# Hybrid layer: gated RWKV recurrence and block attention with output projections

A Trainium2 kernel in Tile, and a series of changes to it. Each change is traced through the code, then its result is given.

The kernel transposes `x` on PE, folds the norm weight in, and works through a list of `jobs`, each covering half of one weight load. ACT and DVE split each half into `hi` and `lo` F32R parts, and PE accumulates three matmul passes into PSUM tiles, nearly all from `pm`, which a `post` function, or `done` for `w_out`, evacuates at the end of a chunk. After every job `pump` advances generators that hold the RWKV recurrence, the 32-row block inverses and the attention, and these take their PSUM tiles from the four `ps` slots. The first jobs run under `tc.manual_schedule` with ACT, DVE and PE in traced order; the generated semaphores order accesses to each tile throughout. `drain(mark)` finishes a named generator before a `post` or a chunk that depends on its results or reuses its tiles.

## The inputs

The reference program's inputs, by name, type and shape:

~~~text
x: float32 [1, 256, 2048]
norm_w: float32 [1, 2048]
w_in: float32 [1, 2048, 12416]
mu_r: float32 [1, 1024]
mu_k: float32 [1, 1024]
mu_v: float32 [1, 1024]
mu_w: float32 [1, 64]
mu_a: float32 [1, 64]
w0: float32 [1, 1024]
w_decay_up: float32 [1, 64, 1024]
a0: float32 [1, 1024]
w_iclr_up: float32 [1, 64, 1024]
k_k: float32 [1, 1024]
k_a: float32 [1, 1024]
r_k: float32 [1, 1024]
gn_w: float32 [1, 1024]
gn_b: float32 [1, 1024]
q_norm_w: float32 [1, 64]
k_norm_w: float32 [1, 64]
w_proj_rwkv: float32 [1, 1024, 2048]
w_proj_moba: float32 [1, 1024, 2048]
w_out: float32 [1, 2048, 2048]
~~~

## The kernel

This version passes the check below.

~~~python
import math
from contextlib import ExitStack
import concourse.bass as bass
import concourse.tile as tile
from concourse import mybir
from concourse.masks import make_identity
from concourse._compat import with_exitstack
F32 = mybir.dt.float32
F32R = mybir.dt.float32r
BF16 = mybir.dt.bfloat16
U8 = mybir.dt.uint8
AF = mybir.ActivationFunctionType
ALU = mybir.AluOpType
AX = mybir.AxisListType
P = 128
D = 2048
S = 256
KT = D // P
IN_COLS = 12416
GN_EPS = 64e-5
RMS_EPS = 1e-6
LAM = math.exp(-0.5)
C_R, C_K, C_V, C_ZA, C_WD = 0, 1024, 2048, 3072, 4096
C_Q, C_KQ, C_VQ, C_ZB = 4224, 5248, 6272, 7296
C_GA, C_GB = 8320, 10368
PV_NORM, PV_MUR, PV_MUK, PV_MUV, PV_W0, PV_A0 = 0, 16, 24, 32, 40, 48
PV_KK, PV_KA, PV_RK, PV_GW, PV_GB = 56, 64, 72, 80, 88
PV_MUWA, PV_QN, PV_KN, PV_N = 96, 97, 98, 99
@with_exitstack
def tile_hybrid_block(ctx: ExitStack, tc: tile.TileContext, x, pv, wdu, wau,
                      w_in, w_pr, w_pm, w_out, out):
    nc = tc.nc
    act, dve, pool, pe, sp = nc.scalar, nc.vector, nc.gpsimd, nc.tensor, nc.sync
    cp = ctx.enter_context(tc.tile_pool(name="cp", bufs=1))
    wp = ctx.enter_context(tc.tile_pool(name="wp", bufs=2))
    sb = ctx.enter_context(tc.tile_pool(name="sb", bufs=1))
    dp = ctx.enter_context(tc.tile_pool(name="dp", bufs=1, space=bass.MemoryType.DRAM))
    pm = ctx.enter_context(tc.tile_pool(name="pm", bufs=4, space=bass.MemoryType.PSUM))
    psd = ctx.enter_context(tc.tile_pool(name="psd", bufs=4, space=bass.MemoryType.PSUM))
    cnt = [0]
    def nm(s):
        cnt[0] += 1
        return f"{s}_{cnt[0]}"
    def T(tag, shape, dt=F32, bufs=1):
        return sb.tile(shape, dt, tag=tag, name=nm(tag), bufs=bufs)
    def PSM():
        return pm.tile([P, 512], F32, tag="pm", name=nm("pm"))
    def PSS():
        return psd.tile([P, 512], F32, tag="ps", name=nm("ps"))
    def C(name, shape, dt=F32):
        return cp.tile(shape, dt, tag=name, name=name)
    def f32(ap):
        return ap.bitcast(F32)
    xs = [[T(t, [P, 1024]) for t in row] for row in (("k", "cs"), ("a", "kk"))]
    def load_x(c0, c1):
        for t in range(2):
            sp.dma_start(xs[t][c0 // 1024][:, c0 % 1024:(c1 - 1) % 1024 + 1],
                         x[t * P:(t + 1) * P, c0:c1])
    load_x(0, 512)
    epsr = C("epsr", [P, 1])
    pool.memset(epsr, RMS_EPS)
    ident = C("ident", [P, P])
    make_identity(nc, ident)
    PV = C("pv", [P, PV_N])
    pool.dma_start(PV, pv)
    warm = C("warm", [P, 1])
    act.activation(warm, epsr, AF.Sqrt)
    epsg = C("epsg", [P, 1])
    pool.memset(epsg, GN_EPS)
    m2 = C("m2", [P, 2, 64], U8)
    mq = C("mq", [P, 2, P], U8)
    mtmp = T("LL1", [P, 3, P])
    mone = T("sg", [P, P])
    pool.memset(mone, 1.0)
    for i, (step, op) in enumerate(((1, ALU.is_gt), (1, ALU.is_ge), (-1, ALU.is_ge))):
        pool.affine_select(mtmp[:, i, :], mone, pattern=[[step, P]], compare_op=op, fill=0.0, base=0,
                           channel_multiplier=-step)
    for i in range(2):
        for p in range(2):
            sl = slice(64 * p, 64 * p + 64)
            dve.tensor_copy(m2[sl, i, :], mtmp[sl, i, sl])
    dve.tensor_copy(mq[:, 1, :], mtmp[:, 2, :])
    dve.tensor_copy(mq[:, 0, :], mone)
    bones = C("bones", [P, P], F32R)
    pool.memset(mone, 0.0)
    pool.memset(mone[0:64, 0:64], 1.0)
    pool.memset(mone[64:128, 64:128], 1.0)
    dve.tensor_copy(bones, mone)
    rst = C("rst", [P, 16, 65], BF16)
    pool.memset(rst, 1.0)
    pool.memset(rst[:, :, 0:1], 0.0)
    omu = C("omu", [P, 25])
    dve.tensor_scalar(omu[:, 0:24], PV[:, PV_MUR:PV_MUR + 24], -1.0, 1.0, ALU.mult, ALU.add)
    dve.tensor_scalar(omu[:, 24:25], PV[:, PV_MUWA:PV_MUWA + 1], -1.0, 1.0, ALU.mult, ALU.add)
    LL = [T(f"LL{p}", [P, 4, 4, 2, 64]) for p in range(2)]
    X64 = T("X64", [P, 16, 64])
    for ap in (LL[0], LL[1], X64):
        pool.memset(ap, 0.0)
    xh = C("xh", [P, KT, S], F32R)
    xl = C("xl", [P, KT, S], F32R)
    ssx = C("ssx", [P, 2, 2])
    rsx = C("rsx", [P, 2])
    rbc = C("rbc", [P, S])
    turned = {}
    def turn_x(*js):
        for j in js:
            turned[j] = pt = PSS()
            for t in range(2):
                for i in range(2):
                    k = 2 * j + i
                    pe.transpose(pt[:, i * S + t * P:i * S + (t + 1) * P],
                                 xs[t][k // 8][:, (k % 8) * P:(k % 8 + 1) * P], ident)
    def scale_hi(j, i):
        k = 2 * j + i
        act.activation(xh[:, k, :], turned[j][:, i * S:(i + 1) * S], AF.Identity,
                       scale=PV[:, PV_NORM + k:PV_NORM + k + 1])
    def scale_lo(j, i):
        k = 2 * j + i
        dve.scalar_tensor_tensor(xl[:, k, :], turned[j][:, i * S:(i + 1) * S],
                                 PV[:, PV_NORM + k:PV_NORM + k + 1], f32(xh[:, k, :]),
                                 ALU.mult, ALU.subtract)
    sqd = T("ep", [P, 1024])
    def square_x(t, hf):
        act.activation(sqd, xs[t][hf], AF.Square, accum_out=ssx[:, t, hf:hf + 1])
    def rms_x():
        dve.tensor_reduce(rsx, ssx, AX.X, ALU.add)
        act.activation(rsx, rsx, AF.Sqrt, bias=epsr, scale=1.0 / D)
        dve.reciprocal(rsx, rsx)
        pt = PSS()
        for t in range(2):
            pe.transpose(pt[:, t * P:(t + 1) * P], rsx[:, t:t + 1].to_broadcast([P, P]), ident)
        dve.tensor_copy(rbc, pt[:, 0:S])
    rbc2 = rbc.rearrange("p (o t) -> p o t", o=1).to_broadcast([P, 2, S])
    def normed(o, ps):
        dve.tensor_tensor(o.rearrange("p (f t) -> p f t", f=2), ps.rearrange("p (f t) -> p f t", f=2),
                          rbc2, ALU.mult)
    queue = []
    urgent = []
    done = set()
    def add_side(gen, mark=None):
        queue.append((gen, mark))
    def step(q):
        while q:
            gen, mark = q[0]
            try:
                next(gen)
                return
            except StopIteration:
                q.pop(0)
                if mark:
                    done.add(mark)
    def step_urgent():
        for gen in list(urgent):
            try:
                next(gen)
            except StopIteration:
                urgent.remove(gen)
    def pump():
        step_urgent()
        step(queue)
    def drain(mark=None):
        while (queue or urgent) and (mark is None or mark not in done):
            step_urgent()
            step(queue)
    jobs = []
    def split_hi(job, i=None):
        if not i:
            job["hi"] = wp.tile([P, 1024], F32R, tag="hi", name=nm("hi"), bufs=3)
            job["src"] = job["raw"][:, job["hf"] * 1024:(job["hf"] + 1) * 1024]
        c = slice(0, 1024) if i is None else slice(512 * i, 512 * i + 512)
        act.activation(job["hi"][:, c], job["src"][:, c], AF.Copy)
    def split_lo(job, i=None):
        if not i:
            job["lo"] = wp.tile([P, 1024], F32R, tag="lo", name=nm("lo"), bufs=3)
        c = slice(0, 1024) if i is None else slice(512 * i, 512 * i + 512)
        dve.tensor_tensor(job["lo"][:, c], job["src"][:, c], f32(job["hi"][:, c]), ALU.subtract)
    loads = []
    def emit_load(j):
        wsrc, r0, nk, c0, w = loads[j]["spec"]
        raw = wp.tile([P, 2048], F32, tag="raw", name=nm("raw"), bufs=2)
        loads[j]["raw"] = raw
        rv = raw.rearrange("p (k c) -> p k c", k=nk)
        cuts = (0, 1, 2, 4) if j == 0 else (0, 2, 4) if j < 3 else (0, nk)
        for ka, kb in zip(cuts, cuts[1:]):
            if j == 2 and ka:
                load_x(1536, 2048)
            sp.dma_start(rv[:, ka:kb, :],
                         wsrc[r0 + ka * P:r0 + kb * P, c0:c0 + w].rearrange("(k p) c -> p k c", p=P))
        if j < 2:
            load_x(*((512, 1024), (1024, 1536))[j])
    def chunk(wsrc, c0, w, kts, mm, post, pre=None, acc=None):
        nk = 2048 // w
        st = {}
        for b in range(kts // nk):
            ld = dict(spec=(wsrc, b * nk * P, nk, c0, w))
            loads.append(ld)
            for hf in range(2):
                jobs.append(dict(ld=len(loads) - 1, hf=hf, st=st, mm=mm, k0=b * nk + hf * nk // 2,
                                 nk=nk // 2, w=w, last=kts - 1, first=(b == 0 and hf == 0),
                                 end=(b == kts // nk - 1 and hf == 1), post=post, pre=pre))
    ordered = {mybir.EngineType.DVE, mybir.EngineType.Activation, mybir.EngineType.PE}
    def run_jobs(look):
        n = len(jobs)
        emitted = [0]
        def ensure(j):
            while emitted[0] <= j and emitted[0] < len(loads):
                emit_load(emitted[0])
                emitted[0] += 1
        def prep(i):
            jb = jobs[i]
            ensure(jb["ld"] + 1)
            jb["raw"] = loads[jb["ld"]]["raw"]
            if i >= KT // 2:
                split_hi(jb)
                split_lo(jb)
            elif i:
                split_hi(jb)
                scale_hi(i, 0)
                scale_hi(i, 1)
                split_lo(jb)
                scale_lo(i, 0)
                scale_lo(i, 1)
            else:
                for u in range(2):
                    split_hi(jb, u)
                    scale_hi(0, u)
                    split_lo(jb, u)
                    scale_lo(0, u)
        def run(i):
            jb = jobs[i]
            if jb["first"] and jb["pre"]:
                jb["pre"]()
            jb["mm"](jb)
            if jb["end"]:
                jb["post"](jb["st"])
            pump()
        wt = PSS()
        with tc.manual_schedule(engines=ordered):
            for _ in range(8):
                pe.transpose(wt[:, 0:P], ident, ident)
            for j, i, turns, sqs in ((None, 0, (0, 1), ()), (None, 1, (), ()), (0, 2, (2, 3), ()),
                                     (1, 3, (), ((0, 0), (1, 0))), (2, 4, (4, 5), ((0, 1), (1, 1))),
                                     (3, 5, (6, 7), ())):
                if j is not None:
                    run(j)
                turn_x(*turns)
                prep(i)
                for a in sqs:
                    square_x(*a)
        for i in range(6, n + look):
            if i < n:
                prep(i)
            if i == 6:
                rms_x()
            if i >= look:
                run(i - look)
    def mm_fm(mh, ml):
        def f(jb):
            st, w, nk = jb["st"], jb["w"], jb["nk"]
            nf = w // P
            if jb["first"]:
                st["ps"] = [PSM() for _ in range((nf + 1) // 2)]
            hi = jb["hi"].rearrange("p (k c) -> p k c", k=nk)
            lo = jb["lo"].rearrange("p (k c) -> p k c", k=nk)
            order = [(i, fi, (ps,)) for i, ps in ((0, 0), (0, 2), (0, 1), (1, 0), (1, 2), (1, 1)) for fi in range(nf)] if (
                jb is jobs[0]) else [(i, fi, (0, 1, 2)) for i in range(nk) for fi in range(nf)]
            for i, fi, passes in order:
                k = jb["k0"] + i
                o = st["ps"][fi // 2][:, (fi % 2) * S:(fi % 2 + 1) * S]
                cs = slice(fi * P, (fi + 1) * P)
                for ps in passes:
                    pe.matmul(o, (hi, hi, lo)[ps][:, i, cs], (mh, ml, mh)[ps](k),
                              start=(k == 0 and fi % 2 == 0 and ps == 0),
                              stop=(k == jb["last"] and ps == 2), skip_group_check=True)
        return f
    def mm_tm(sh, sl, cuts=((0, 0, 512), (1, 0, 512)), done=None):
        def f(jb):
            st, w, nk = jb["st"], jb["w"], jb["nk"]
            if jb["first"]:
                st["ps"] = [PSS() if i > 1 else PSM() for i in range(len(cuts))]
            hi = jb["hi"].rearrange("p (k c) -> p k c", k=nk)
            lo = jb["lo"].rearrange("p (k c) -> p k c", k=nk)
            order = [(i, q) for i in range(nk) for q in range(len(cuts))]
            for i, q in sorted(order, key=lambda e: e[1]) if jb is jobs[-1] else order:
                t, ca, cb = cuts[q]
                k = jb["k0"] + i
                o = st["ps"][q][:, 0:cb - ca]
                ts, cs, end = slice(t * P, (t + 1) * P), slice(ca, cb), k == jb["last"]
                pe.matmul(o, sh[:, k, ts], hi[:, i, cs], start=(k == 0), stop=False)
                pe.matmul(o, sh[:, k, ts], lo[:, i, cs], start=False, stop=False)
                pe.matmul(o, sl[:, k, ts], hi[:, i, cs], start=False, stop=end)
                if end and done:
                    done(o, t, ca, cb)
        return f
    fm_x = mm_fm(lambda k: xh[:, k, :], lambda k: xl[:, k, :])
    tm_x = mm_tm(xh, xl)
    R = [dict(), dict()]
    wa = C("wa", [P, S])
    xx = C("xx", [P, 4, S], F32R)
    def shift_post(key, tag, g, mu0, o0):
        def post(st):
            o = T(tag, [P, 4, S])
            for fi in range(4):
                if fi % 2 == 0:
                    tp = T("qsq", [P, 512])
                    normed(tp, st["ps"][fi // 2])
                ps = tp[:, (fi % 2) * S:(fi % 2 + 1) * S]
                col = 4 * g + fi
                act.activation(o[:, fi, :], ps, AF.Identity, scale=omu[:, o0 + col:o0 + col + 1])
                dve.scalar_tensor_tensor(o[:, fi, 1:S], ps[:, 0:S - 1],
                                         PV[:, mu0 + col:mu0 + col + 1], o[:, fi, 1:S],
                                         ALU.mult, ALU.add)
            R[g][key] = o
        return post
    def wa_post(st):
        ps = T("qsq", [P, S])
        dve.tensor_tensor(ps, st["ps"][0][:, 0:S], rbc, ALU.mult)
        act.activation(wa, ps, AF.Identity, scale=omu[:, 24:25])
        dve.scalar_tensor_tensor(wa[:, 1:S], ps[:, 0:S - 1], PV[:, PV_MUWA:PV_MUWA + 1],
                                 wa[:, 1:S], ALU.mult, ALU.add)
        act.activation(wa[0:64], wa[0:64], AF.Tanh)
        for i in range(2):
            src = wa[64 * i:64 * i + 64]
            for sl in (slice(0, 64), slice(64, 128)):
                act.activation(xx[sl, 2 * i, :], src, AF.Copy)
            for sl in (slice(0, 64), slice(64, 128)):
                dve.tensor_tensor(xx[sl, 2 * i + 1, :], src, f32(xx[64 * i:64 * i + 64, 2 * i, :]),
                                  ALU.subtract)
    def rsqrt_bc(n, eps_ap, scale):
        act.activation(n, n, AF.Sqrt, bias=eps_ap, scale=scale)
        dve.reciprocal(n, n)
    def head_sums(ps, parts, half):
        for i in range(2):
            fs = slice((2 * half + i) * S, (2 * half + i + 1) * S)
            for u in range(2):
                pe.matmul(ps[:, i * S:(i + 1) * S], bones, parts[u][:, fs], start=(u == 0),
                          stop=(u == 1))
    def rwkv_elem(g):
        r = R[g]
        lr = T("ep", [P, 2, 512])
        for i, src in enumerate((wdu, wau)):
            for sl in (slice(0, 64), slice(64, 128)):
                act.dma_start(lr[sl, i, :], src[:, g * 512:(g + 1) * 512])
        yield
        yield
        th = T("bk", [P, 2, 512], F32R)
        lw = T("lora", [P, 2, 512], F32R)
        act.activation(th[64:128], lr[64:128], AF.Copy)
        act.activation(lw[0:64], lr[0:64], AF.Copy)
        dve.tensor_tensor(lw[64:128], lr[64:128], f32(th[64:128]), ALU.subtract)
        yield
        sg = T("sg", [P, 4, 4, 65])
        a = T("a", [P, 4, S])
        pool.memset(sg[:, :, :, 0:1], 0.0)
        for half in range(2):
            pw, pa = PSS(), PSS()
            for i in range(2):
                fi = 2 * half + i
                col = 4 * g + fi
                fs = slice(fi * P, (fi + 1) * P)
                for j, ps in enumerate((pw, pa)):
                    o = ps[:, i * S:(i + 1) * S]
                    pe.matmul(o, lw[:, j, fs], xx[:, 2 * j, :], start=True, stop=False)
                    pe.matmul(o, lw[:, j, fs], xx[:, 2 * j + 1, :], start=False, stop=True)
                act.activation(sg[:, fi, :, 1:65],
                               pw[:, i * S:(i + 1) * S].rearrange("p (c t) -> p c t", c=4),
                               AF.Sigmoid, bias=PV[:, PV_W0 + col:PV_W0 + col + 1])
                act.activation(a[:, fi, :], pa[:, i * S:(i + 1) * S], AF.Sigmoid,
                               bias=PV[:, PV_A0 + col:PV_A0 + col + 1])
            yield
        cs = T("cs", [P, 16, 65])
        dve.tensor_tensor_scan(cs.rearrange("p a b -> p (a b)"), rst.rearrange("p a b -> p (a b)"),
                               sg.rearrange("p f c t -> p (f c t)"), 0.0, ALU.mult, ALU.add)
        yield
        cc = T("sg", [P, 16, 65])
        dve.tensor_tensor(cc, cs, cs[:, :, 32:33].to_broadcast([P, 16, 65]), ALU.subtract)
        yield
        ep = T("ep", [P, 4, 4, 65])
        em = T("cs", [P, 4, 4, 65])
        act.activation(ep.rearrange("p f c t -> p (f c) t"), cc, AF.Exp, scale=-LAM)
        act.activation(em.rearrange("p f c t -> p (f c) t"), cc, AF.Exp, scale=LAM)
        fac = T("fac", [P, 4, 3])
        dve.tensor_tensor(fac, ep[:, :, 0:3, 64], em[:, :, 1:4, 0], ALU.mult)
        r["fac"] = fac
        yield
        k = r["k"]
        kk = T("kk", [P, 4, S])
        sn = T("bk", [P, 2, 1024])
        sq = sn[:, 0, :].rearrange("p (f t) -> p f t", f=4)
        for fi in range(4):
            col = 4 * g + fi
            dve.tensor_scalar(kk[:, fi, :], k[:, fi, :], PV[:, PV_KK + col:PV_KK + col + 1], None,
                              ALU.mult)
        act.activation(sq, kk, AF.Square)
        yield
        sqv = sq.rearrange("p f t -> p (f t)")
        sqh, sql = (T(t, [P, 1024], F32R) for t in ("sg", "ar"))
        act.activation(sqh, sqv, AF.Copy)
        dve.tensor_tensor(sql, sqv, f32(sqh), ALU.subtract)
        yield
        for half in range(2):
            pn = PSS()
            head_sums(pn, (sqh, sql), half)
            n = sn[:, 1, 512 * half:512 * half + 512]
            act.activation(n, pn, AF.Sqrt)
            dve.tensor_scalar(n, n, 1e-12, None, ALU.max)
            v = kk[:, 2 * half:2 * half + 2, :].rearrange("p f t -> p (f t)")
            dve.reciprocal(n, n)
            dve.tensor_tensor(v, v, n, ALU.mult)
        yield
        ar = T("ar", [P, 4, 4, 2, 64])
        r["ar"], r["ep"] = ar, ep
        kk4 = kk.rearrange("p f (c t) -> p f c t", c=4)
        dve.tensor_tensor(ar[:, :, :, 0, :], kk4, ep[:, :, :, 0:64], ALU.mult)
        t1 = sq
        for fi in range(4):
            col = 4 * g + fi
            dve.tensor_scalar(t1[:, fi, :], a[:, fi, :], -1.0, PV[:, PV_KA + col:PV_KA + col + 1],
                              ALU.add, ALU.mult)
        yield
        dve.scalar_tensor_tensor(k, t1, 1.0, k, ALU.add, ALU.mult)
        yield
        dve.scalar_tensor_tensor(a, kk, -1.0, a, ALU.mult, ALU.mult)
        yield
        bk = T("bk", [P, 4, 4, 2, 64])
        r["bk"] = bk
        a4 = a.rearrange("p f (c t) -> p f c t", c=4)
        k4 = k.rearrange("p f (c t) -> p f c t", c=4)
        for p in range(2):
            sl = slice(64 * p, 64 * p + 64)
            dve.tensor_tensor(bk[sl, :, :, p, :], a4[sl], em[sl, :, :, 1:65], ALU.mult)
            pool.tensor_tensor(bk[sl, :, :, 1 - p, :], k4[sl], em[sl, :, :, 1:65], ALU.mult)
            yield
    def rwkv_r(g):
        r = R[g]
        rr, k, ep, ar, bk = r["r"], r["k"], r["ep"], r["ar"], r["bk"]
        dve.tensor_tensor(ar[:, :, :, 1, :], rr.rearrange("p f (c t) -> p f c t", c=4),
                          ep[:, :, :, 1:65], ALU.mult)
        yield
        for fi in range(4):
            col = 4 * g + fi
            dve.scalar_tensor_tensor(rr[:, fi, :], rr[:, fi, :], PV[:, PV_RK + col:PV_RK + col + 1],
                                     k[:, fi, :], ALU.mult, ALU.mult)
        yield
        rv = rr.rearrange("p f t -> p (f t)")
        rh, rl = T("a", [P, 1024], F32R), T("cs", [P, 1024], F32R)
        act.activation(rh, rv, AF.Copy)
        dve.tensor_tensor(rl, rv, f32(rh), ALU.subtract)
        r["rr"] = (rh, rl)
        yield
        for fi in range(4):
            pss = [PSS() for _ in range(2)]
            for c in range(4):
                for p in range(2):
                    sl = slice(64 * p, 64 * p + 64)
                    pe.matmul(pss[p][:, c * P:(c + 1) * P],
                              bk[sl, fi, c].rearrange("p a t -> p (a t)"),
                              ar[sl, fi, c].rearrange("p a t -> p (a t)"), start=True, stop=True)
            for p in range(2):
                dve.copy_predicated(
                    LL[p][:, fi].rearrange("p c a t -> p c (a t)"),
                    m2.rearrange("p a t -> p (a t)").rearrange("p (o t) -> p o t", o=1)
                    .to_broadcast([P, 4, P]),
                    pss[p].rearrange("p (c t) -> p c t", c=4))
            yield
        G = T("sg", [64, 32, 32])
        gd = dp.tile([4, 4, 4, 32, 32], F32, tag="gd", name=nm("gd"))
        for b in range(4):
            h = b % 2
            for fi in range(4):
                act.dma_start(gd[b, fi].rearrange("c s t -> s c t"),
                              LL[b // 2][32 * b:32 * b + 32, fi, :, 0, 32 * h:32 * h + 32])
        act.dma_start(G, gd.rearrange("b f c s t -> (b f c) s t"))
        Ti = T("kk", [64, 32, 32])
        pool.memset(Ti, 0.0)
        pool.memset(Ti.rearrange("p a b -> p (a b)")[:, 0:1024:33], 1.0)
        r["G"], r["Ti"] = G, Ti
    def inverse(g):
        r = R[g]
        G, Ti = r["G"], r["Ti"]
        for j in range(31):
            nt = 31 - j
            tmp = T("tmp", [64, 256], bufs=2)
            tv = tmp[:, 0:nt * (j + 1)].rearrange("p (t s) -> p t s", t=nt)
            gcol = G[:, j, j + 1:32].rearrange("p (t o) -> p t o", o=1)
            trow = Ti[:, j:j + 1, 0:j + 1]
            dve.tensor_tensor(tv, gcol.to_broadcast([64, nt, j + 1]),
                              trow.to_broadcast([64, nt, j + 1]), ALU.mult)
            dst = Ti[:, j + 1:32, 0:j + 1]
            dve.tensor_tensor(dst, dst, tv, ALU.add)
            if j % 2:
                yield
        td = dp.tile([4, 16, 32, 32], F32, tag="td", name=nm("td"))
        act.dma_start(td.rearrange("b h t s -> (b h) t s"), Ti)
        DB = T("cs", [P, 2, 16, 32])
        Dn = DB[:, 0]
        r["DB"] = DB
        for b in range(4):
            act.dma_start(Dn[32 * b:32 * b + 32], td[b].rearrange("h t s -> t h s"))
        for _ in range(5):
            yield
    def merge(g):
        r = R[g]
        Dn, BT = r["DB"][:, 0], r["DB"][:, 1]
        for b in range(4):
            dve.transpose(X64[32 * b:32 * b + 32, :, 32 * (b % 2):32 * (b % 2) + 32],
                          Dn[32 * b:32 * b + 32])
        yield
        pbt = [PSS() for _ in range(2)]
        for i in range(2):
            lo, hi = slice(64 * i, 64 * i + 32), slice(64 * i + 32, 64 * i + 64)
            for fi in range(4):
                for c in range(4):
                    hc = fi * 4 + c
                    pe.matmul(pbt[i][hi, hc * 32:hc * 32 + 32], LL[i][lo, fi, c, 0, 32:64],
                              Dn[lo, hc, :], start=True, stop=True)
            act.activation(BT[hi].rearrange("p a b -> p (a b)"), pbt[i][hi, :], AF.Copy)
        yield
        px = [PSS() for _ in range(2)]
        for i in range(2):
            lo, hi = slice(64 * i, 64 * i + 32), slice(64 * i + 32, 64 * i + 64)
            for hc in range(16):
                pe.matmul(px[i][lo, hc * 32:hc * 32 + 32], BT[hi, hc, :], X64[hi, hc, 32:64],
                          start=True, stop=True)
            act.activation(X64[lo, :, 32:64], px[i][lo, :].rearrange("p (a b) -> p a b", b=32),
                           AF.Copy)
        yield
    yaT = C("yaT", [P, 8, S])
    def rwkv_tr(g):
        r = R[g]
        v, bk, rr = r["v"], r["bk"], r["r"]
        UV = T("UV", [P, 4, 2, 4, 64])
        BK = T("BK", [P, 3, 512])
        r["UV"], r["BK"] = UV, BK
        pool.memset(UV[0:64, :, 0], 0.0)
        pool.memset(UV[64:128, :, 1], 0.0)
        for cp_ in range(2):
            ps = PSS()
            for fi in range(4):
                pe.transpose(ps[:, fi * P:(fi + 1) * P], v[:, fi, cp_ * P:(cp_ + 1) * P], ident)
            p4 = ps.rearrange("q (f p e) -> q f p e", f=4, p=2)
            for cc in range(2):
                sl = slice(64 * cc, 64 * cc + 64)
                for p in range(2):
                    so = slice(64 - 64 * p, 128 - 64 * p)
                    act.activation(UV[so, 2 * cp_ + cc, p], p4[sl, :, p, :], AF.Copy)
            yield
        for half in range(2):
            ps = PSS()
            fs = slice(2 * half, 2 * half + 2)
            head_sums(ps, r["rr"], half)
            ya = yaT[:, 4 * g + 2 * half:4 * g + 2 * half + 2, :]
            dve.tensor_tensor(ya.rearrange("p f t -> p (f t)"),
                              v[:, fs, :].rearrange("p f t -> p (f t)"), ps, ALU.mult)
            for i in range(2):
                col = 4 * g + 2 * half + i
                dve.tensor_scalar(ya[:, i, :], ya[:, i, :], PV[:, PV_GB + col:PV_GB + col + 1], None,
                                  ALU.add)
            yield
        for c in range(3):
            ps = PSS()
            for fi in range(4):
                pe.transpose(ps[:, fi * P:(fi + 1) * P],
                             bk[:, fi, c].rearrange("p a t -> p (a t)"), ident)
            act.activation(BK[:, c, :], ps, AF.Copy)
            yield
    def zipped(a, b):
        live = [a, b]
        while live:
            for x in list(live):
                try:
                    next(x)
                except StopIteration:
                    live.remove(x)
            if live:
                yield
    def rwkv_mid(g):
        yield
        yield from zipped(inverse(g), rwkv_tr(g))
        yield from merge(g)
    def chunk_sums(ps, c0, c, which, UV, ar, St):
        for fi in range(4):
            for p in range(2):
                pe.matmul(ps[64 * p:64 * p + 64, c0 + 64 * fi:c0 + 64 * fi + 64],
                          LL[p][:, fi, c, which, :], UV[:, c, p, fi, :], start=(fi == 0),
                          stop=(c == 0), skip_group_check=True)
        if c:
            for fi in range(4):
                for p in range(2):
                    sl = slice(64 * p, 64 * p + 64)
                    pe.matmul(ps[sl, c0 + 64 * fi:c0 + 64 * fi + 64], ar[sl, fi, c, which, :],
                              St[sl, fi, :], start=False, stop=True, skip_group_check=True)
    def rwkv_v(g):
        r = R[g]
        ar, UV, BK, fac = r["ar"], r["UV"], r["BK"], r["fac"]
        heads = [(p, fi, slice(64 * p, 64 * p + 64), slice(64 * fi, 64 * fi + 64))
                 for fi in range(4) for p in range(2)]
        St = None
        for c in range(4):
            ps = PSS()
            Zs = T("Zs", [P, 256])
            chunk_sums(ps, 0, c, 0, UV, ar, St)
            act.activation(Zs, ps[:, 0:256], AF.Copy)
            yield
            ps = PSS()
            for p, fi, sl, cols in heads:
                pe.matmul(ps[sl, cols], X64[sl, fi * 4 + c, :], Zs[sl, cols], start=True, stop=True)
            for p in range(2):
                sl = slice(64 * p, 64 * p + 64)
                act.activation(UV[sl, c, p], ps[sl, 0:256].rearrange("q (f e) -> q f e", f=4),
                               AF.Copy)
            yield
            nSt = None
            if c < 3:
                ps = PSS()
                for p, fi, sl, cols in heads:
                    pe.matmul(ps[sl, cols], BK[:, c, fi * P + 64 * p:fi * P + 64 * p + 64],
                              UV[:, c, p, fi, :], start=True, stop=True)
                nSt = T("St", [P, 4, 64], bufs=2)
                ps4 = ps[:, 0:256].rearrange("p (f v) -> p f v", f=4)
                if c:
                    dve.tensor_tensor(nSt, St, ps4, ALU.add)
                    ps4 = nSt
                dve.tensor_tensor(nSt, ps4, fac[:, :, c:c + 1].to_broadcast([P, 4, 64]), ALU.mult)
            if c % 2 == 0:
                py = PSS()
            chunk_sums(py, (c % 2) * 256, c, 1, UV, ar, St)
            St = nSt
            if c % 2:
                urgent.append(group_norm(g, c // 2, py))
            yield
    def group_norm(g, cp_, py):
        py8 = py.rearrange("p (h e) -> p h e", h=8)
        st = T("st", [P, 2, 8])
        def bc(ap, n=P, h=8):
            return ap.rearrange("p (h o) -> p h o", o=1).to_broadcast([n, h, 64])
        dve.tensor_reduce(st[:, 0, :], py8, AX.X, ALU.add)
        dve.tensor_scalar(st[:, 0, :], st[:, 0, :], 1.0 / 64, None, ALU.mult)
        YY = T("a", [P, 2, 8, 64])
        Y, y2 = YY[:, 0], YY[:, 1]
        dve.tensor_tensor(Y, py8, bc(st[:, 0, :]), ALU.subtract)
        act.activation(y2, Y, AF.Square)
        yield
        dve.tensor_reduce(st[:, 1, :], y2, AX.X, ALU.add)
        rsqrt_bc(st[:, 1, :], epsg, 1.0 / 64)
        yield
        Yt = y2.rearrange("p (f q) e -> p f q e", f=4)
        for p in range(2):
            for cc in range(2):
                sl, so = slice(64 * p, 64 * p + 64), slice(64 * cc, 64 * cc + 64)
                dve.tensor_tensor(Yt[so, :, p, :], Y[sl, 4 * cc:4 * cc + 4, :],
                                  bc(st[sl, 1, 4 * cc:4 * cc + 4], 64, 4), ALU.mult)
        yield
        yield
        ps = PSS()
        Yf = y2.rearrange("p h e -> p (h e)")
        for fi in range(4):
            pe.transpose(ps[:, fi * P:(fi + 1) * P], Yf[:, fi * P:(fi + 1) * P], ident)
        for fi in range(4):
            ya = yaT[:, 4 * g + fi, cp_ * P:(cp_ + 1) * P]
            dve.scalar_tensor_tensor(ya, ps[:, fi * P:(fi + 1) * P],
                                     PV[:, PV_GW + 4 * g + fi:PV_GW + 4 * g + fi + 1], ya,
                                     ALU.mult, ALU.add)
        yield
    M = [dict(), dict()]
    oT = C("oT", [P, 8, S])
    def qk_post(key, g):
        tag = ("qn", "kn")["qk".index(key)]
        def trans(qn):
            qT = T(tag, [P, 4, S])
            M[g][key] = qT
            w = PV[:, PV_QN:PV_QN + 1] if key == "q" else PV[:, PV_KN:PV_KN + 1]
            yield
            yield
            yield
            for half in range(2):
                ps = PSS()
                for i in range(2):
                    fi = 2 * half + i
                    for t in range(2):
                        pe.transpose(ps[:, i * S + t * P:i * S + (t + 1) * P],
                                     qn[:, t, fi * P:(fi + 1) * P], ident)
                act.activation(qT[:, 2 * half:2 * half + 2, :].rearrange("p f t -> p (f t)"), ps,
                               AF.Identity, scale=w)
            yield
        def post(st):
            qn = T("qkn", [P, 2, 512])
            ss = T("ss" + key, [P, 2, 8])
            for t in range(2):
                sq = T("qsq", [P, 512])
                act.activation(sq, st["ps"][t], AF.Square, scale=rsx[:, t:t + 1])
                dve.tensor_reduce(ss[:, t, :], sq.rearrange("p (h e) -> p h e", h=8), AX.X, ALU.add)
            ssf = ss.rearrange("p t h -> p (t h)")
            rsqrt_bc(ssf, epsr, 1.0 / 64)
            for t in range(2):
                dve.tensor_scalar(ss[:, t, :], ss[:, t, :], rsx[:, t:t + 1], None, ALU.mult)
            for t in range(2):
                dve.tensor_tensor(qn[:, t, :].rearrange("p (h e) -> p h e", h=8),
                                  st["ps"][t].rearrange("p (h e) -> p h e", h=8),
                                  ss[:, t, :].rearrange("p (h o) -> p h o", o=1).to_broadcast(
                                      [P, 8, 64]), ALU.mult)
            urgent.append(trans(qn))
        return post
    def vq_post(g):
        def post(st):
            vq = T("vq", [P, 2, 512])
            for t in range(2):
                act.activation(vq[:, t, :], st["ps"][t], AF.Identity, scale=rsx[:, t:t + 1])
            M[g]["v"] = vq
        return post
    def moba(g):
        q, k, v = M[g]["q"], M[g]["k"], M[g]["v"]
        smt = [T(t, [P, 2, 512]) for t in ("sg", "cs")]
        for ap in smt:
            pool.memset(ap, -1e30)
        yield
        prs = T("bk", [P, 2, 2, 512])
        pts = T("ar", [P, 2, 2, 4, P])
        us = [dict(u=u, nh=2 if u else 4, nk=S if u else P) for u in range(3)]
        halves = [slice(0, 64), slice(64, 128)]
        po = []
        def logits(w):
            u, nh, nk = w["u"], w["nh"], w["nk"]
            pss = [PSS() for _ in range(2)]
            for i in range(nh):
                fi = i if u == 0 else 2 * (u - 1) + i
                for p, rows in enumerate(halves):
                    pe.matmul(pss[p][:, i * nk:(i + 1) * nk],
                              q[rows, fi, 0:P] if u == 0 else q[rows, fi, P:S],
                              k[rows, fi, 0:nk], start=True, stop=True)
            if u == 0:
                mask = mq[:, 1:2, :].to_broadcast([P, 4, P])
            else:
                mask = mq.rearrange("p a t -> p (a t)").rearrange(
                    "p (o t) -> p o t", o=1).to_broadcast([P, 2, S])
            w["Pr"], w["sum"] = [], []
            for p in range(2):
                sm = smt[u > 0][:, p, :].rearrange("p (a b) -> p a b", a=nh)
                dve.copy_predicated(sm, mask, pss[p].rearrange("p (f t) -> p f t", f=nh))
                mx = T("mx", [P, 4], bufs=2)
                dve.tensor_reduce(mx[:, 0:nh], sm, AX.X, ALU.max)
                dve.tensor_scalar(mx[:, 0:nh], mx[:, 0:nh], -0.125, None, ALU.mult)
                Pr = prs[:, u % 2, p, :].rearrange("p (a b) -> p a b", a=nh)
                sums = T("smx", [P, 4], bufs=4)
                for i in range(nh):
                    act.activation(Pr[:, i, :], sm[:, i, :], AF.Exp, scale=0.125,
                                   bias=mx[:, i:i + 1], accum_out=sums[:, i:i + 1])
                w["Pr"].append(Pr)
                w["sum"].append(sums)
        def normal(w, p):
            nh, nk, sums, Pr = w["nh"], w["nk"], w["sum"][p], w["Pr"][p]
            dve.reciprocal(sums[:, 0:nh], sums[:, 0:nh])
            dve.tensor_tensor(Pr, Pr, sums[:, 0:nh].rearrange(
                "p (h o) -> p h o", o=1).to_broadcast([P, nh, nk]), ALU.mult)
        def turn(w, p):
            ps = PSS()
            for i in range(4):
                pe.transpose(ps[:, i * P:(i + 1) * P],
                             prs[:, w["u"] % 2, p, i * P:(i + 1) * P], ident)
            act.activation(pts[:, w["u"] % 2, p].rearrange("p a t -> p (a t)"), ps, AF.Copy)
        def pv(w):
            u = w["u"]
            pt = pts[:, u % 2]
            if u < 2:
                po.append(PSS())
            o = po[-1]
            for i in range(4 if u == 0 else 2):
                fi = i if u == 0 else 2 * (u - 1) + i
                for b in range(1 if u == 0 else 2):
                    for p, rows in enumerate(halves):
                        col = slice(fi * P + 64 * p, fi * P + 64 * p + 64)
                        pe.matmul(o[rows, fi * P:(fi + 1) * P], v[:, b, col],
                                  pt[:, p, i if u == 0 else 2 * i + b, :],
                                  start=(b == 0), stop=(b == (u > 0)), skip_group_check=True)
            if u != 1:
                t = slice(0, P) if u == 0 else slice(P, S)
                act.activation(oT[:, 4 * g:4 * g + 4, t], o.rearrange("p (f t) -> p f t", f=4),
                               AF.Copy)
        logits(us[0])
        yield
        for n in range(3):
            normal(us[n], 0)
            normal(us[n], 1)
            if n < 2:
                logits(us[n + 1])
            yield
            turn(us[n], 0)
            yield
            turn(us[n], 1)
            yield
            pv(us[n])
            yield
    gates = {}
    gslots = []
    def gate_post(key, i):
        def post(st):
            if not gates:
                for tag, n in (("LL0", 4), ("LL1", 4), ("X64", 2), ("UV", 4), ("a", 2)):
                    gt = T(tag, [P, n, 512])
                    gslots.extend(gt[:, u, :] for u in range(n))
            for j in range(2):
                gt = gslots.pop(0)
                normed(gt, st["ps"][j])
                act.activation(gt, gt, AF.Sigmoid)
                gates[key, 2 * i + j] = gt
        return post
    ysp = {}
    zsil = {}
    def z_post(key, i, tag):
        def post(st):
            zs = T(tag, [P, 2, 512])
            zsil[key, i] = zs
            for j in range(2):
                sg = T("qsq", [P, 512])
                normed(zs[:, j, :], st["ps"][j])
                act.activation(sg, zs[:, j, :], AF.Sigmoid)
                dve.tensor_tensor(zs[:, j, :], zs[:, j, :], sg, ALU.mult)
        return post
    def y_split(key, src):
        for i in range(2):
            tags = ((("qn", "kn"), ("vq", "v")), (("bk",), ("BK", "ep")))["ba".index(key)][i]
            if len(tags) == 1:
                yy = T(tags[0], [P, 2, 4, S], F32R)
                yh, yl = yy[:, 0], yy[:, 1]
            else:
                yh, yl = T(tags[0], [P, 4, S], F32R), T(tags[1], [P, 4, S], F32R)
            ysp.setdefault((key, "h"), []).append(yh)
            ysp.setdefault((key, "l"), []).append(yl)
            y = src[:, 4 * i:4 * i + 4, :].rearrange("p f t -> p (f t)")
            zs = zsil[key, i].rearrange("p a t -> p (a t)")
            hv, lv = yh.rearrange("p f t -> p (f t)"), yl.rearrange("p f t -> p (f t)")
            dve.tensor_tensor(y, y, zs, ALU.mult)
            act.activation(hv, y, AF.Copy)
            yield
            dve.tensor_tensor(lv, y, f32(hv), ALU.subtract)
            yield
    def fm_y(key):
        return mm_fm(lambda k: ysp[key, "h"][k // 4][:, k % 4, :],
                     lambda k: ysp[key, "l"][k // 4][:, k % 4, :])
    mrg = {}
    def pb_post(i):
        def post(st):
            mt = T(("ar", "sg")[i % 2], [P, 2, 512])
            for j in range(2):
                m1 = mt[:, j, :]
                dve.tensor_tensor(m1, gates["b", 2 * i + j], st["ps"][j], ALU.mult)
                mrg[i, j] = m1
        return post
    mh_t, ml_t = [], []
    def pa_post(i):
        def post(st):
            if not mh_t:
                mh_t.append(cp.tile([P, KT, S], F32R, tag="xh", name="mgh"))
                ml_t.append(cp.tile([P, KT, S], F32R, tag="xl", name="mgl"))
            mt = T(("cs", "kk")[i % 2], [P, 2, 512])
            for j in range(2):
                m = mt[:, j, :]
                dve.tensor_tensor(m, gates["a", 2 * i + j], st["ps"][j], ALU.mult)
                dve.tensor_tensor(m, m, mrg[i, j], ALU.add)
                f0 = 4 * i + 2 * j
                hv = mh_t[0][:, f0:f0 + 2, :].rearrange("p f t -> p (f t)")
                lv = ml_t[0][:, f0:f0 + 2, :].rearrange("p f t -> p (f t)")
                act.activation(hv, m, AF.Copy)
                dve.tensor_tensor(lv, m, f32(hv), ALU.subtract)
        return post
    def out_pre(i, st_x):
        def pre():
            xt = T(("k", "r")[i % 2], [P, 2, 512])
            for t in range(2):
                xr = xt[:, t, :]
                act.dma_start(xr, x[t * P:(t + 1) * P, i * 512:(i + 1) * 512])
                st_x[t] = xr
        return pre
    def out_done(i, st_x):
        def done(ps, t, ca, cb):
            o = st_x[t][:, ca:cb]
            dve.tensor_tensor(o, o, ps, ALU.add)
            (act if t and not ca else sp).dma_start(
                out[t * P:(t + 1) * P, i * 512 + ca:i * 512 + cb], o)
        return done
    def out_mm(cuts, done):
        return lambda jb: mm_tm(mh_t[0], ml_t[0], cuts, done)(jb)
    def then(post, *gens):
        def f(st):
            post(st)
            for gen, mark in gens:
                add_side(gen, mark)
        return f
    def need(mark):
        return lambda: drain(mark)
    def with_need(mark, post):
        def f(st):
            drain(mark)
            post(st)
        return f
    for g in range(2):
        c = 512 * g
        chunk(w_in, C_K + c, 512, KT, fm_x, shift_post("k", "k", g, PV_MUK, 8))
        post = shift_post("r", "r", g, PV_MUR, 0)
        if g == 0:
            chunk(w_in, C_WD, 128, KT, fm_x, then(wa_post, (rwkv_elem(0), "e0")))
        else:
            post = then(post, (rwkv_elem(1), "e1"))
        chunk(w_in, C_R + c, 512, KT, fm_x, then(post, (rwkv_r(g), f"r{g}")))
        vp = then(shift_post("v", "v", g, PV_MUV, 16), (rwkv_mid(g), f"i{g}"), (rwkv_v(g), f"v{g}"))
        chunk(w_in, C_V + c, 512, KT, fm_x, with_need("v0", vp) if g else vp)
        qp = qk_post("q", g)
        chunk(w_in, C_Q + c, 512, KT, tm_x, with_need("m0", qp) if g else qp)
        chunk(w_in, C_KQ + c, 512, KT, tm_x, qk_post("k", g))
        chunk(w_in, C_VQ + c, 512, KT, tm_x, then(vq_post(g), (moba(g), f"m{g}")))
    for i in range(2):
        chunk(w_in, C_ZB + 512 * i, 512, KT, fm_x, z_post("b", i, ("k", "r")[i]))
    for i in range(2):
        post = z_post("a", i, ("qkn", "lora")[i])
        if i == 1:
            post = then(post, (y_split("b", oT), None), (y_split("a", yaT), "y"))
        chunk(w_in, C_ZA + 512 * i, 512, KT, fm_x, post)
    for ki, key in enumerate("ab"):
        for i in range(4):
            chunk(w_in, (C_GA if key == "a" else C_GB) + 512 * i, 512, KT, fm_x,
                  with_need("v1", gate_post(key, i)))
    for i in range(4):
        chunk(w_pm, 512 * i, 512, 8, fm_y("b"), pb_post(i), pre=need("y"))
        chunk(w_pr, 512 * i, 512, 8, fm_y("a"), pa_post(i))
    for i in range(4):
        sx = {}
        cuts = ((0, 0, 512), (1, 0, 256), (1, 256, 512)) if i == 3 else ((0, 0, 512), (1, 0, 512))
        chunk(w_out, 512 * i, 512, KT, out_mm(cuts, out_done(i, sx)), lambda st: None,
              pre=out_pre(i, sx))
    run_jobs(2)
    drain()
_W = ["w_in", "w_proj_rwkv", "w_proj_moba", "w_out"]
def kernel(**inputs):
    import numpy as np
    import concourse.bacc as bacc
    from concourse.bass_utils import run_bass_kernel_spmd
    a = {k: np.ascontiguousarray(v) for k, v in inputs.items()}
    def cols(name):
        return a[name].reshape(-1, P).T
    pv = np.concatenate(
        [cols(n) for n in ("norm_w", "mu_r", "mu_k", "mu_v", "w0", "a0", "k_k", "k_a", "r_k",
                            "gn_w", "gn_b")]
        + [np.concatenate([a["mu_w"].reshape(-1), a["mu_a"].reshape(-1)]).reshape(P, 1)]
        + [np.concatenate([a[n].reshape(-1)] * 2).reshape(P, 1) for n in ("q_norm_w", "k_norm_w")],
        axis=1)
    feeds = {
        "x": a["x"].reshape(S, D),
        "pv": np.ascontiguousarray(pv),
        "w_decay_up": a["w_decay_up"].reshape(64, 1024),
        "w_iclr_up": a["w_iclr_up"].reshape(64, 1024),
        "w_in": a["w_in"].reshape(D, IN_COLS),
        "w_proj_rwkv": a["w_proj_rwkv"].reshape(1024, D),
        "w_proj_moba": a["w_proj_moba"].reshape(1024, D),
        "w_out": a["w_out"].reshape(D, D),
    }
    nc = bacc.Bacc("TRN2", target_bir_lowering=False, num_devices=1)
    arrays, args = {}, []
    for name, v in feeds.items():
        arrays[f"in_{name}_dram"] = v
        args.append(nc.dram_tensor(f"in_{name}_dram", v.shape, mybir.dt.from_np(v.dtype),
                                   kind="ExternalInput").ap())
    args.append(nc.dram_tensor("out_0_dram", (S, D), F32, kind="ExternalOutput").ap())
    with tile.TileContext(nc, schedule_with_timeline_sim=True) as tc:
        tile_hybrid_block(tc, *args)
    r = run_bass_kernel_spmd(nc, [arrays], core_ids=[0])
    return r.results[0]["out_0_dram"].reshape(1, S, D)
~~~

## The check

Each version is built for the chip and then run in the instruction-level simulator with its race detector on. The run must end, and the outputs must be finite and agree with the reference within bounds. A version can fail by a data race (a PSUM bank conflict among them), a semaphore race, a deadlock, NaN or inf, wrong values, a read of memory that it has not written, or a refusal by the build. The simulator fills memory that was never written with NaN and refuses most reads of bytes that still belong to an earlier tile. Tile gives a tile its slot at its first write; tiles of one tag take their slots in the order in which the code first writes them, while other ready work may be reordered; a deadlock over slots is found when the kernel is built.

## Change 1, to the kernel above

~~~diff
--- before.py
+++ after.py
@@ -506,14 +506,13 @@
             dve.transpose(X64[32 * b:32 * b + 32, :, 32 * (b % 2):32 * (b % 2) + 32],
                           Dn[32 * b:32 * b + 32])
         yield
+        part = [(i, slice(64 * i, 64 * i + 32), slice(64 * i + 32, 64 * i + 64)) for i in range(2)]
         pbt = [PSS() for _ in range(2)]
-        for i in range(2):
-            lo, hi = slice(64 * i, 64 * i + 32), slice(64 * i + 32, 64 * i + 64)
-            for fi in range(4):
-                for c in range(4):
-                    hc = fi * 4 + c
-                    pe.matmul(pbt[i][hi, hc * 32:hc * 32 + 32], LL[i][lo, fi, c, 0, 32:64],
-                              Dn[lo, hc, :], start=True, stop=True)
+        for hc in range(16):
+            for i, lo, hi in part:
+                pe.matmul(pbt[i][hi, hc * 32:hc * 32 + 32], LL[i][lo, hc // 4, hc % 4, 0, 32:64],
+                          Dn[lo, hc, :], start=True, stop=True)
+        for i, lo, hi in part:
             act.activation(BT[hi].rearrange("p a b -> p (a b)"), pbt[i][hi, :], AF.Copy)
         yield
         px = [PSS() for _ in range(2)]
~~~

The change issues the first group of matmuls in `merge` with `hc` outermost and the two values of `i` alternating, and moves both copies into `BT` after all of them. Two things are to be checked: whether `hc // 4` and `hc % 4` pick the `LL` block that belongs to `Dn[lo, hc, :]`, and whether alternating `start=True` writes leave every finished column of `pbt[0]` and `pbt[1]` intact.

`hc` runs from 0 to 15, and the loop it replaces set `hc = fi * 4 + c` with `fi` and `c` each running from 0 to 3. So `hc // 4` is `fi` and `hc % 4` is `c`. `part` holds `lo` 0:32 with `hi` 32:64 for `i` = 0, and 64:96 with 96:128 for `i` = 1, the same slices as the old loop. Each matmul pairs the `LL[i]` block with the `Dn[lo, hc, :]` block of its own head and chunk.

`pbt[0]` and `pbt[1]` are [128, 512] fp32 tiles, one 2 KiB bank each, so the alternating writes never meet in a bank. Within a bank every matmul writes its own 32 columns once and accumulates nothing. The Trainium skill's PSUM page says that a starting matmul clears the written bits of its region and leaves the data, so finished columns stand. Sixteen times 32 fills all 512 columns before the copies read `pbt[i][hi, :]`. Both tiles are now open together, which needs two of the four `ps` slots; no `ps` tile with readers still to come is open when `merge` runs.

Verdict: it passes the check.

Result: the version passed the check.

## Change 2, to the kernel above

~~~diff
--- before.py
+++ after.py
@@ -86,6 +86,10 @@
     pool.memset(mone[0:64, 0:64], 1.0)
     pool.memset(mone[64:128, 64:128], 1.0)
     dve.tensor_copy(bones, mone)
+    sel2 = C("sel2", [P, 2])
+    pool.memset(sel2, 0.0)
+    pool.memset(sel2[0:64, 0:1], 1.0)
+    pool.memset(sel2[64:128, 1:2], 1.0)
     rst = C("rst", [P, 16, 65], BF16)
     pool.memset(rst, 1.0)
     pool.memset(rst[:, :, 0:1], 0.0)
@@ -247,13 +251,15 @@
                 prep(i)
                 for a in sqs:
                     square_x(*a)
-        for i in range(6, n + look):
-            if i < n:
-                prep(i)
-            if i == 6:
-                rms_x()
-            if i >= look:
-                run(i - look)
+        with tc.manual_schedule(engines={mybir.EngineType.PE}):
+            for i in range(6, n + look):
+                if i < n:
+                    prep(i)
+                if i == 6:
+                    rms_x()
+                if i >= look:
+                    run(i - look)
+            drain()
     def mm_fm(mh, ml):
         def f(jb):
             st, w, nk = jb["st"], jb["w"], jb["nk"]
@@ -778,15 +784,17 @@
                                AF.Copy)
         logits(us[0])
         yield
+        logits(us[1])
+        yield
         for n in range(3):
             normal(us[n], 0)
+            yield
             normal(us[n], 1)
-            if n < 2:
-                logits(us[n + 1])
-            yield
             turn(us[n], 0)
             yield
             turn(us[n], 1)
+            if n == 0:
+                logits(us[2])
             yield
             pv(us[n])
             yield
@@ -928,7 +936,6 @@
         chunk(w_out, 512 * i, 512, KT, out_mm(cuts, out_done(i, sx)), lambda st: None,
               pre=out_pre(i, sx))
     run_jobs(2)
-    drain()
 _W = ["w_in", "w_proj_rwkv", "w_proj_moba", "w_out"]
 def kernel(**inputs):
     import numpy as np
~~~

The change adds an unused `sel2`, fixes PE order over the later jobs and the final `drain()`, and moves `logits` and the yields in `moba`. Two things are to be checked: whether PE's traced order lets every PSUM and SBUF slot be released before the instruction that needs it, and whether `logits(us[2])` overwrites `prs`, `smt` and `smx` slots only after their last readers.

With `look` 2, iteration `i` traces `prep(i)` and then `run(i - 2)`. `hi` and `lo` have three slots, so `prep(i)` reuses those of job `i - 3`, whose matmuls were traced one iteration earlier. A chunk opens at most two of the four `pm` slots, and its `post` or `done` is traced before the next chunk's matmuls. `prep(6)` reads `turned[6]` before another `ps` tile is opened. After that, among `ps` tiles, `turned[7]`, `py`, the `po` tile of `us[1]` and the last chunk's third accumulator stay open between steps, never two together, and at no point within a step are more than two others open. Every slot wait therefore ends with work traced earlier. The other SBUF tags are reused in the traced order of the passing version, except that `moba` gains one yield, and `with_need("m0", qp)` still finishes it first.

`logits(us[2])` writes `prs[:, 0]` after `turn(us[0], 0)` and `turn(us[0], 1)`, its last readers. It shares `smt[1]` with `us[1]`, whose reads all lie inside `logits(us[1])`; the mask is the same, so the -1e30 entries stay. Its two `smx` tiles are the fifth and sixth of four slots, and the first two were last read by the two `normal` calls on `us[0]`, already traced. `sel2` has no reader.

Verdict: it passes the check.

Result: the version passed the check.

## Change 3, to the kernel above

~~~diff
--- before.py
+++ after.py
@@ -475,6 +475,8 @@
         pool.memset(Ti, 0.0)
         pool.memset(Ti.rearrange("p a b -> p (a b)")[:, 0:1024:33], 1.0)
         r["G"], r["Ti"] = G, Ti
+    def oth(b):
+        return slice((32 * b + 64) % P, (32 * b + 64) % P + 32)
     def inverse(g):
         r = R[g]
         G, Ti = r["G"], r["Ti"]
@@ -496,7 +498,7 @@
         Dn = DB[:, 0]
         r["DB"] = DB
         for b in range(4):
-            act.dma_start(Dn[32 * b:32 * b + 32], td[b].rearrange("h t s -> t h s"))
+            act.dma_start(Dn[oth(b)], td[b].rearrange("h t s -> t h s"))
         for _ in range(5):
             yield
     def merge(g):
~~~

The change adds `oth(b)`, a partition slice 64 rows away modulo 128, and uses it as the destination of the loads of `td[b]` into `Dn`. Two things are to be checked: whether `dve.transpose` in `merge` reads block `b` from the rows where `inverse` loaded `td[b]`, and whether the matmul into `pbt[i]` pairs `LL[i][lo]` with the `Dn[lo]` block of the same heads and half.

`oth(b)` gives rows 64:96, 96:128, 0:32 and 32:64 for `b` = 0 to 3. The four slices are disjoint and cover all 128 rows, so every row of `Dn` is written. `merge` still transposes `Dn[32 * b:32 * b + 32]` into `X64` at the same rows. Block 0 of `X64` therefore receives `td[2]`, block 1 `td[3]`, block 2 `td[0]` and block 3 `td[1]`.

`gd[b]` was filled from `LL[b // 2]`, so `td[0]` and `td[1]` invert the two diagonal halves for heads with `p` = 0, and `td[2]` and `td[3]` those for `p` = 1. The shift of 64 keeps the half and swaps `p`. For `i` = 0 the matmul pairs `LL[0][0:32]` with `Dn[0:32]`, which now holds the inverses of the `p` = 1 heads, and `i` = 1 is crossed the same way.

`rwkv_v` then multiplies `X64[sl, fi * 4 + c, :]` by `Zs[sl, cols]` of the same `p`. Each head is solved with its partner's diagonal blocks around its own `LL` block, in both groups. Everything stays ordered and finite, but `UV`, the state and the output are wrong.

Verdict: it gives wrong values.

Result: the version gave wrong values.

~~~text
output 0 (1, 256, 2048): relative error 5.219e-02 (under 2e-2 is asked for); farthest at (0, 129, 1300): 58.56281661987305 for 120.35843658447266
~~~
